# A change to a kernel

A Trainium2 kernel in raw Bass. Each change is traced through the code before it is run; then its result is given, and at the end why.

## The inputs

From the reference program:

~~~python
D_MODEL = 1024
BATCH = 1
SEQ = 256
DEPTH = 2
HEAD_DIM = 64
V_DIM = 2 * HEAD_DIM
ATTN_W = D_MODEL // 2
N_HEADS = ATTN_W // V_DIM
QK_W = N_HEADS * 2 * HEAD_DIM
CONV_W = D_MODEL // 2
CONV_K = 3
N_CONV_GROUPS = 8
D_FF = (((8 * D_MODEL) // 3 + 255) // 256) * 256
NUM_BUCKETS = 32
MAX_EXACT = NUM_BUCKETS // 2
MAX_DISTANCE = 128
Q_BLOCK = 128
NORM_EPS = 1e-6
SUBLN_EPS = 1e-5
COL_SIZES = (QK_W, QK_W, ATTN_W, CONV_W, CONV_W, CONV_W, D_MODEL, D_MODEL)
IN_COLS = sum(COL_SIZES)
kernel_name = "hybrid_diffattn_shortconv_macaron"
_drawn_inputs = setup_inputs
def setup_inputs(seed: int = 0) -> dict:
    key = jax.random.key(seed)
    ks = jax.random.split(key, 24)
    nrm = lambda k, shape, fan_in, s=1.0: jax.random.normal(k, shape, jnp.float32) * (s * fan_in ** -0.5)
    gain = lambda k, shape: 1.0 + 0.05 * jax.random.normal(k, shape, jnp.float32)
    return {
        "x": jax.random.normal(ks[0], (BATCH, SEQ, D_MODEL), jnp.float32),
        "norm_ffn1_g": gain(ks[1], (DEPTH, D_MODEL)),
        "ffn1_w_gate": nrm(ks[2], (DEPTH, D_MODEL, D_FF), D_MODEL),
        "ffn1_w_up": nrm(ks[3], (DEPTH, D_MODEL, D_FF), D_MODEL),
        "ffn1_w_down": nrm(ks[4], (DEPTH, D_FF, D_MODEL), D_FF),
        "norm_mix_g": gain(ks[5], (DEPTH, D_MODEL)),
        "w_in": nrm(ks[6], (DEPTH, D_MODEL, IN_COLS), D_MODEL),
        "lambda_q1": 0.1 * jax.random.normal(ks[7], (DEPTH, HEAD_DIM), jnp.float32),
        "lambda_k1": 0.1 * jax.random.normal(ks[8], (DEPTH, HEAD_DIM), jnp.float32),
        "lambda_q2": 0.1 * jax.random.normal(ks[9], (DEPTH, HEAD_DIM), jnp.float32),
        "lambda_k2": 0.1 * jax.random.normal(ks[10], (DEPTH, HEAD_DIM), jnp.float32),
        "subln_g": gain(ks[11], (DEPTH, V_DIM)),
        "rel_bias": 0.5 * jax.random.normal(ks[12], (NUM_BUCKETS, N_HEADS), jnp.float32),
        "conv_w": nrm(ks[13], (DEPTH, CONV_K, CONV_W), CONV_K),
        "w_branch_attn": nrm(ks[14], (DEPTH, ATTN_W, D_MODEL), ATTN_W),
        "w_branch_conv": nrm(ks[15], (DEPTH, CONV_W, D_MODEL), CONV_W),
        "w_out": nrm(ks[16], (DEPTH, D_MODEL, D_MODEL), D_MODEL),
        "norm_ffn2_g": gain(ks[17], (DEPTH, D_MODEL)),
        "ffn2_w_gate": nrm(ks[18], (DEPTH, D_MODEL, D_FF), D_MODEL),
        "ffn2_w_up": nrm(ks[19], (DEPTH, D_MODEL, D_FF), D_MODEL),
        "ffn2_w_down": nrm(ks[20], (DEPTH, D_FF, D_MODEL), D_FF),
        "final_g": gain(ks[21], (D_MODEL,)),
    }
def setup_inputs(seed=0):
    import zlib
    import numpy as np
    out = dict(_drawn_inputs(seed))
    spreads = {}
    factors = {'lambda_q2': 5.733}
    for name, (base, spread) in spreads.items():
        noise = np.random.default_rng([zlib.crc32(name.encode()), seed]).standard_normal(out[name].shape)
        drawn = base * np.exp(spread * noise) if base else spread * noise
        out[name] = __import__('jax').numpy.asarray(drawn.astype(out[name].dtype))
    for name, factor in factors.items():
        out[name] = (out[name] * factor).astype(out[name].dtype)
    return out
~~~

## The kernel

This version passes the check below. Parts that the changes do not touch are left out, as marked.

~~~python
import math
from contextlib import ExitStack, contextmanager
import numpy as np
import concourse.bass as bass
from concourse import mybir
F32 = mybir.dt.float32
F32R = mybir.dt.float32r
ACT = mybir.ActivationFunctionType
ALU = mybir.AluOpType
AX = mybir.AxisListType
P = 128
D_MODEL, SEQ, DEPTH = 1024, 256, 2
# ... lines 13 to 18 left out
CONV_K = 3
D_FF = (((8 * D_MODEL) // 3 + 255) // 256) * 256
NUM_BUCKETS = 32
MAX_EXACT = NUM_BUCKETS // 2
MAX_DISTANCE = 128
NORM_EPS = 1e-6
SUBLN_EPS = 1e-5
MASKED = -1.0e30
KT = D_MODEL // P
FT = D_FF // P
QT = SEQ // P
PAIR = 2
COLS = PAIR * P
# ... lines 32 to 38 stand in the diff
HALF = D_MODEL // 2
LAST_K = UK * COLS // HALF
LAST_UNITS = FT // LAST_K
LAST_COLS = HALF // 2
ACT_COLS = 448
VK = UK * COLS // ATTN_W
CONV_T = CONV_W // P
HEAD_ITERS = N_HEADS
VALUE_COL = 2 * QK_W
CONV_COLS = tuple(2 * QK_W + ATTN_W + n * CONV_W for n in range(3))
GATE_COL = 2 * QK_W + ATTN_W + 3 * CONV_W
GATE_SETS = 2 * D_MODEL // (2 * COLS)
BRANCH_ITERS = KT // PAIR // 2
OUT_UNITS = KT // (UK * COLS // HALF)
GK = UK * COLS // (2 * COLS)
GU_UNITS = KT // GK
# ... lines 55 to 88 left out
def loop(eng, n, per, first=0):
    with eng.Fori(first, n) as i:
        before = {c: (c.fixed - first * step, c.moving) for c, step in per.items()}
        for c, step in per.items():
            c.fixed, c.moving = c.fixed - first * step, c.moving + i * step
# ... lines 94 to 98 left out
def wait(eng, *pairs):
    for _, value in pairs:
        if not isinstance(value, int):
            eng.compute_val(value)
    for sem, value in pairs:
        eng.wait_ge(sem, value)
def trunk(nc, x, norm_ffn1_g, ffn1_w_gate, ffn1_w_up, ffn1_w_down, norm_mix_g, w_in,
# ... lines 106 to 108 left out
    with ExitStack() as ctx:
# ... lines 110 to 113 left out
        def sem(name):
            return ctx.enter_context(nc.semaphore(name))
        raw = sb("raw", [RING, UK, COLS])
        w_hi = sb("w_hi", [RING, UK, COLS], F32R)
        w_lo = sb("w_lo", [RING, UK, COLS], F32R)
        x_tok = sb("x_tok", [QT, D_MODEL])
        xm = sb("xm", [KT, 2 * SEQ], F32R)
# ... lines 121 to 127 left out
        y_tok = x_tok
# ... lines 129 to 158 left out
        KEYS = SEQ + P
# ... lines 160 to 180 left out
        first_g = sb("first_g", [KT])
# ... lines 182 to 199 left out
        rows_dram = nc.dram_tensor("rows_scratch", (N_HEADS, BIAS_LEN), F32, kind="Internal").ap()
        bias_rows = proj[:, 0:2 * N_HEADS, :].rearrange("p k n -> p (k n)")[:, 0:N_HEADS * BIAS_LEN] \
            .rearrange("p (h m) -> p h m", h=N_HEADS)
        bias_dram = nc.dram_tensor("bias_scratch", (N_HEADS, P * BIAS_LEN), F32, kind="Internal").ap()
        acc = [psum(f"acc{s}", [PAIR, 2 * SEQ]) for s in range(ACCS)]
        score = psum("score", [2, 2 * SEQ])
        mixed = psum("mixed", [2, 2 * SEQ])
        ps_c, ps_d = mixed[:, 0, :], mixed[:, 1, :]
        side = [score[:, 0, :], score[:, 1, :], ps_c, ps_d]
        prob_t_ps = ps_c[:, 0:KEYS]
        pv_ps = ps_d[:, SEQ:SEQ + QT * V_DIM].rearrange("p (t d) -> p t d", t=QT)
        rstd_ps = ps_c[:, 0:SEQ]
        gain_ps = acc[1][:, 1, 0:KT]
# ... lines 213 to 218 stand in the diff
            "gain_loaded", "pars_loaded", "lam_loaded", "table_loaded"))
        bias_stored, bias_loaded, out_stored = sem("bias_stored"), sem("bias_loaded"), sem("out_stored")
        hi_split = sem("hi_split")
        hid_turned, hid_out = sem("hid_turned"), sem("hid_out")
        hid_back = [sem(f"hid_back{b}") for b in range(2)]
        set_by_token, set_turned, set_out = sem("set_by_token"), sem("set_turned"), sem("set_out")
        proj_ready, x_back = sem("proj_ready"), sem("x_back")
        conv_back = [sem(f"conv_back{n}") for n in range(3)]
        attn_blocks, attn_out, attn_back = sem("attn_blocks"), sem("attn_out"), sem("attn_back")
        gate_back = [sem(f"gate_back{g}") for g in range(GATE_SETS)]
        lo_split = sem("lo_split")
        used = sem("used")
        acc_copied = sem("acc_copied")
# ... lines 232 to 234 left out
        x_new, squared, xm_hi, xm_lo = (sem(n) for n in ("x_new", "squared", "xm_hi", "xm_lo"))
# ... lines 236 to 249 left out
        y_by_act, y_by_dve, gain_halved = sem("y_by_act"), sem("y_by_dve"), sem("gain_halved")
        attn_ms_ready, attn_inv_ready, attn_scaled, attn_turned, attn_gained, attn_hi = (sem(n) for n in (
            "attn_ms_ready", "attn_inv_ready", "attn_scaled", "attn_turned", "attn_gained", "attn_hi"))
        mix_lo, conv_ready, conv_hi = sem("mix_lo"), sem("conv_ready"), sem("conv_hi")
        gates_done, merged_ready, merged_hi, merged_lo = (sem(n) for n in (
            "gates_done", "merged_ready", "merged_hi", "merged_lo"))
        vec_step, act_step = sem("vec_step"), sem("act_step")
        ident_zeroed, ident_ready, ones_ready = sem("ident_zeroed"), sem("ident_ready"), sem("ones_ready")
        x_turned, lam_multiplied, lam_summed, lam_exped = (sem(n) for n in (
            "x_turned", "lam_multiplied", "lam_summed", "lam_exped"))
        gain_turned, gain_ready, table_cast = sem("gain_turned"), sem("gain_ready"), sem("table_cast")
        rows_stored, rows_loaded = sem("rows_stored"), sem("rows_loaded")
        x_first, places_loaded = sem("x_first"), sem("places_loaded")
# ... lines 263 to 268 stand in the diff
            return v.rearrange("(k p) -> p k", p=P)
        def tokens_last(v):
            return v.rearrange("p (a k t n) -> p k t a n", a=QUARTERS, k=PAIR, t=QT)
        def in_quarters(v):
            return v.rearrange("p k (t a n) -> p k t a n", t=QT, a=QUARTERS)
        def set_by_channel(v):
            return v.rearrange("p (j a k t n) -> p j k t a n", j=2, a=QUARTERS, k=PAIR, t=QT)
        def gate_tile(n):
            return (KT + 4 * n) % (2 * KT)
        def cols_of(c):
            return slice(c * HALF, (c + 1) * HALF)
        block = ctx.enter_context(nc.Block())
        @block.sync
        def _(sp):
            split = Count(1)
            slot = [0]
            def load(src):
                s = slot[0] % RING
                middle = src.shape[1] // 2
                halves = src[:, 0:middle], src[:, middle:]
                for half in halves:
                    sp.lower_ap_dma(half)
                wait(sp, (lo_split, split.now))
                sp.dma_start(raw[:, s, 0:middle, :], halves[0]).then_inc(loaded[s], 16)
                sp.dma_start(raw[:, s, middle:2 * middle, :], halves[1]).then_inc(loaded[s], 16)
                split.add()
# ... lines 295 to 301 stand in the diff
                for half in halves:
# ... lines 303 to 314 stand in the diff
                    for u in range(GU_UNITS):
                        gate_up_unit(wg, wu, l, i * COLS, u)
            def rows(w, l):
                return w[bass.ds(l, 1)].rearrange("o (k p) n -> p (o k) n", p=P)
            def quarter(w, l, col, n):
                load(rows(w, l)[:, n * UK:(n + 1) * UK, col:col + COLS])
            def by_token(w, l, col, units=range(KT // VK)):
                for k in (u * VK for u in units):
                    s = slot[0] % RING
                    wait(sp, (lo_split, split.now))
                    for n in range(VK):
                        sp.dma_start(by_rows(raw[:, s, :, :], VK)[:, n:n + 1, :], rows(w, l)[
                            :, k + n:k + n + 1, col:col + HALF]).then_inc(loaded[s], 16)
                    split.add()
                    slot[0] += 1
            def down(w, l):
                for c in range(2):
                    for k in range(0, FT, LAST_K):
                        s = slot[0] % RING
                        wait(sp, (lo_split, split.now))
                        for n in range(LAST_K):
                            sp.dma_start(by_rows(raw[:, s, :, :], LAST_K)[:, n:n + 1, :], rows(w, l)[
                                :, k + n:k + n + 1, cols_of(c)]).then_inc(loaded[s], 16)
                        split.add()
                        slot[0] += 1
            def load_x(part_at, sem_at):
                sp.dma_start(x_tok[:, :, part_at],
                             x[0].rearrange("(t p) d -> p t d", p=P)[:, :, part_at]).then_inc(sem_at, 16)
            def first_units(u):
                if u == 0:
                    load_x(slice(COLS, 2 * COLS), x_loaded[0])
                if u == 1:
                    load_x(slice(2 * COLS, D_MODEL), x_loaded[1])
            load_x(slice(0, COLS), x_first)
            for l in range(DEPTH):
                gate_up(ffn1_w_gate, ffn1_w_up, l, None if l else first_units)
                down(ffn1_w_down, l)
                for j in range(2):
                    quarter(w_in, l, j * COLS, 0)
                by_token(w_in, l, VALUE_COL, range(0, 2))
                for j in range(2):
                    quarter(w_in, l, j * COLS, 1)
# ... lines 357 to 359 left out
                for n in range(2):
                    quarter(w_in, l, QK_W + COLS, n)
                for col in CONV_COLS:
                    by_token(w_in, l, col)
                for g in range(GATE_SETS):
                    by_token(w_in, l, GATE_COL + gate_tile(g) * P)
                with loop(sp, BRANCH_ITERS, {split: 4}) as i:
                    for w in (w_branch_conv, w_branch_attn):
                        for j in range(2):
                            load(rows(w, l)[:, :, bass.ds(i * (2 * COLS) + j * COLS, COLS)])
# ... lines 370 to 373 left out
            for t in range(QT):
                sp.wait_ge(y_by_dve, t + 1)
                sp.dma_start(out[0, t * P:(t + 1) * P, ACT_COLS:], y_tok[:, t, ACT_COLS:]).then_inc(out_stored, 16)
            sp.wait_ge(out_stored, 16 * 2 * QT)
        @block.gpsimd
        def _(pool):
# ... lines 380 to 398 left out
            def shuffles(first=0):
                for k in range(first, GU_ITERS):
# ... lines 401 to 409 left out
            def half_written(to, j):
# ... lines 411 to 413 left out
                for a in range(QUARTERS):
                    pool.dma_start(to.rearrange("(b i) (j a f) -> j a i b f", b=QUARTERS, j=2, a=QUARTERS)[j, a],
                                   set_turned_at[j][a * QUARTER:(a + 1) * QUARTER, :].rearrange(
                                       "i (b f) -> i b f", b=QUARTERS)).then_inc(set_out, 16)
            def shuffle_set(to, back_at, back_sem):
                half_written(to, 0)
                half_written(to, 1)
                pool.wait_ge(set_out, sets_out.now)
                pool.dma_start(back_at, to).then_inc(back_sem, 16)
# ... lines 423 to 456 left out
            for s in range(2):
                last = nc.gpsimd.tensor_tensor(lam_prod[:, s, :], lam_rows[:, 2 * s, :], lam_rows[:, 2 * s + 1, :],
                                               ALU.mult)
# ... lines 460 to 471 left out
            for l in range(DEPTH):
                nc.gpsimd.tensor_scalar(pars[:, l, P_SUBLN:P_SUBLN + 1], pars[:, l, P_SUBLN:P_SUBLN + 1],
                                        1.0 - lambda_init(l), None, ALU.mult).then_inc(pars_ready, 1)
# ... lines 475 to 501 left out
        def _(act):
# ... lines 503 to 519 left out
            def hi(tiles=UK):
                s = slot[0] % RING
                wait(act, (loaded[s], loads.now + 32), (used, split.now + 1))
                nc.scalar.copy(w_hi[:, s, 0:tiles, :], raw[:, s, 0:tiles, :]).then_inc(hi_split, 1)
# ... lines 524 to 527 left out
            def copy_acc(units):
# ... lines 529 to 531 left out
                nc.scalar.copy(acc_lo[s][:, :, :], acc[s][:, :, SEQ:2 * SEQ]).then_inc(acc_copied, 1)
# ... lines 533 to 538 left out
            def square_of(c, t):
                nc.scalar.activation(square[:, QT * c + t, :], x_tok[:, t, cols_of(c)], ACT.Square, scale=D_MODEL ** -0.5,
                                     accum_out=norm_sums[:, c, t:t + 1]).then_inc(squared, 1)
            def rounded_x(c, gains):
                for p in (2 * c, 2 * c + 1):
                    turns.add()
                    wait(act, (x_turned, turns.now))
                    for k in range(PAIR):
                        kt = p * PAIR + k
                        last = nc.scalar.activation(xm[:, kt, 0:SEQ], turned_x[p % 2][:, k * SEQ:(k + 1) * SEQ],
                                                    ACT.Copy, scale=cur[:, gains + kt:gains + kt + 1])
                    last.then_inc(xm_hi, 1)
            def rounded_half(j, gains):
# ... lines 552 to 555 left out
                for k in range(PAIR):
                    kt = j * PAIR + k
                    last = nc.scalar.activation(xm[:, kt, 0:SEQ].rearrange("p (t a n) -> p t a n", t=QT, a=QUARTERS),
                                                set_by_channel(x_raw)[:, j, k], ACT.Copy,
                                                scale=cur[:, gains + kt:gains + kt + 1])
                last.then_inc(xm_hi, 1)
# ... lines 562 to 568 left out
            def last_down():
                for u in range(LEAD, 2 * LAST_UNITS):
# ... lines 571 to 577 left out
                    if u - LEAD - LAST_UNITS - 1 in range(QT):
                        t = u - LEAD - LAST_UNITS - 1
                        wait(act, (y_ready, t + 1))
                        nc.scalar.activation(square[:, t, :], y_tok[:, t, cols_of(0)],
                                             ACT.Square, scale=D_MODEL ** -0.5,
                                             accum_out=out_sums[:, 0, t:t + 1]).then_inc(y_squared, 1)
                def last_squares(n, t, cols):
                    wait(act, (y_ready, QT + n))
                    nc.scalar.activation(acc_lo[t][:, :, :].rearrange("p k n -> p (k n)")[:, cols.start - HALF:cols.stop - HALF],
                                         y_tok[:, t, cols], ACT.Square, scale=D_MODEL ** -0.5,
# ... lines 588 to 592 left out
                def stored(t):
                    wait(act, (out_rstd_ready, t + 1), (y_first_gained, t + 1))
                    nc.scalar.activation(y_tok[:, t, 0:ACT_COLS], y_gained[:, t, 0:ACT_COLS], ACT.Copy,
                                         scale=out_rstd[:, t:t + 1]).then_inc(y_by_act, 1)
# ... lines 597 to 606 left out
            def rounded(kt, b, moving=False):
# ... lines 608 to 612 left out
                nc.scalar.copy(in_quarters(hm[:, at(kt), 0:SEQ]), tokens_last(back[b])).then_inc(hid_hi, 1)
            def silu_of_set(*needs, units=GU_UNITS):
                units_done.add(units)
                wait(act, (used, units_done.now), (acc_summed, sets.now + ACCS), *needs)
                for t in range(QT):
                    nc.scalar.activation(silu[:, t, :], acc[sets.fixed % ACCS][:, t, 0:COLS], ACT.Silu,
                                         scale=rstd_tok[:, t:t + 1]).then_inc(silu_done, 1)
# ... lines 620 to 648 left out
            def ffn(gains, next_gains, first=False, last=False):
                if first:
# ... lines 651 to 665 left out
                def gate_up(kt, b, moving, units=GU_UNITS):
# ... lines 667 to 671 left out
                    rounded(kt, b, moving)
                gate_up(0, 0, False, GU_UNITS if first else 2)
# ... lines 674 to 679 left out
                if first:
                    bias_copy()
                if last:
                    last_down()
                    return
                sets.add(2)
                units_done.add(2 * LAST_UNITS)
                for n in range(2 * LAST_UNITS):
                    hi()
                    if n == HID_LAST_BUT_ONE:
                        rounded((GU_ITERS - 2) * PAIR, 1)
                    if n == HID_LAST:
                        rounded((GU_ITERS - 1) * PAIR, 0)
                    if n == X_SQUARED:
                        squares(0)
                    if n - X_ROUNDED in range(2):
# ... lines 696 to 701 stand in the diff
                act.wait_ge(x_turned, p + 1)
                for k in range(PAIR):
                    last = nc.scalar.activation(xm[:, p * PAIR + k, 0:SEQ], turned_x[p][:, k * SEQ:(k + 1) * SEQ],
# ... lines 705 to 711 stand in the diff
            split.add()
            slot[0] += 1
            hi()
            pair_hi(1)
            hi()
            pair_hi(2)
            pair_hi(3)
            for l in range(DEPTH):
                ffn(P_NEXT, P_MIX, first=l == 0)
                def set_of_tokens(*needs):
                    units_done.add(GU_UNITS)
                    wait(act, (used, units_done.now), (acc_summed, sets.now + ACCS), (set_turned, 2 * turned_sets.now),
                         *needs)
                    turned_sets.add()
                    for t in range(QT):
                        nc.scalar.activation(set_tok[:, :, :, t], acc[sets.fixed % ACCS][:, t, :].rearrange(
                            "p (q k n) -> p q k n", q=2, k=PAIR), ACT.Copy, scale=rstd_tok[:, t:t + 1]).then_inc(set_by_token, 1)
# ... lines 729 to 745 left out
                for t in range(QT):
                    nc.scalar.activation(v_tok[:, t, :], score[:, t, :], ACT.Copy,
                                         scale=rstd_tok[:, t:t + 1]).then_inc(v_scaled, 1)
# ... lines 749 to 796 left out
                for h in range(N_HEADS):
                    for t in range(QT):
                        n = h * QT + t
                        last = nc.scalar.activation(attn[:, h, t, :], attn[:, h, t, :], ACT.Copy,
                                                    scale=attn_rstd[:, n:n + 1])
                last.then_inc(attn_scaled, 1)
                wait(act, (conv_in_ready, layers.now))
                for t in range(CONV_T):
                    tap = P_CONV + (CONV_K - 1) * CONV_T + t
                    last = nc.scalar.activation(conv[:, t, :], conv_in[:, t, :], ACT.Copy, scale=cur[:, tap:tap + 1])
# ... lines 807 to 817 left out
                nc.scalar.activation(attn[:, :, :, :].rearrange("p h t (a n) -> p (h t) a n", a=QUARTERS),
                                     attn_back_at.rearrange("p (a m n) -> p m a n", a=QUARTERS, m=N_HEADS * QT),
                                     ACT.Copy, scale=cur[:, P_SUBLN:P_SUBLN + 1]).then_inc(attn_gained, 1)
# ... lines 821 to 856 left out
        def _(dve):
# ... lines 858 to 878 left out
            def lo(tiles=UK):
                s = slot[0] % RING
                wait(dve, (hi_split, split.now + 1))
                nc.vector.tensor_tensor(w_lo[:, s, 0:tiles, :], raw[:, s, 0:tiles, :], w_hi[:, s, 0:tiles, :],
# ... lines 883 to 885 left out
            def sum_acc():
# ... lines 887 to 890 left out
                nc.vector.tensor_tensor(sums[s][:, :, :], acc[s][:, :, 0:SEQ], acc_lo[s][:, :, :],
# ... lines 892 to 900 left out
            def new_x(c, factor, units):
                bank = acc[sets.fixed % ACCS]
# ... lines 903 to 905 left out
                for t in range(QT):
                    x_at = x_tok[:, t, cols_of(c)]
                    nc.vector.scalar_tensor_tensor(out=x_at, in0=bank[:, t, :], scalar=factor, in1=x_at, op0=ALU.mult,
# ... lines 909 to 911 left out
            def remainder_x(c, gains):
                for p in (2 * c, 2 * c + 1):
                    pair.add()
                    wait(dve, (xm_hi, pair.now))
                    for k in range(PAIR):
                        kt = p * PAIR + k
                        last = nc.vector.scalar_tensor_tensor(
                            out=xm[:, kt, SEQ:2 * SEQ], in0=turned_x[p % 2][:, k * SEQ:(k + 1) * SEQ],
                            scalar=cur[:, gains + kt:gains + kt + 1], in1=xm[:, kt, 0:SEQ].bitcast(F32),
                            op0=ALU.mult, op1=ALU.subtract)
                    last.then_inc(xm_lo, 1)
            def turn_half(j):
                wait(dve, (set_out, sets_out.now))
                for k in range(PAIR):
                    col = (j * PAIR + k) * P
                    last = nc.vector.transpose(
                        set_turned_at[j].rearrange("p (b k t n) -> p k b t n", b=QUARTERS, k=PAIR, t=QT)[:, k],
                        x_tok[:, :, col:col + P].rearrange("p t (b n) -> p b t n", b=QUARTERS))
# ... lines 930 to 932 left out
            def remainder_half(j, gains):
                pair.add()
                wait(dve, (xm_hi, pair.now))
                for k in range(PAIR):
                    kt = j * PAIR + k
                    for t in range(QT):
                        hi_at, lo_at = (xm[:, kt, a + t * P:a + (t + 1) * P].rearrange("p (a n) -> p a n", a=QUARTERS)
                                        for a in (0, SEQ))
                        last = nc.vector.scalar_tensor_tensor(
                            out=lo_at, in0=set_by_channel(x_raw)[:, j, k, t], scalar=cur[:, gains + kt:gains + kt + 1],
                            in1=hi_at.bitcast(F32), op0=ALU.mult, op1=ALU.subtract)
# ... lines 944 to 950 left out
            def refine(result, start, square):
                t = newton[:, 0:square.shape[1]]
                own(nc.vector.scalar_tensor_tensor(out=t, in0=start, scalar=-0.5, in1=start, op0=ALU.mult,
                                                   op1=ALU.mult))
                own(nc.vector.tensor_tensor(t, t, square, ALU.mult))
                own(nc.vector.scalar_tensor_tensor(out=result, in0=t, scalar=1.5, in1=start, op0=ALU.add,
                                                   op1=ALU.mult))
# ... lines 958 to 961 left out
            def hid_of_set(b):
                bank = acc[sets.fixed % ACCS]
# ... lines 964 to 966 left out
                for t in range(QT):
                    wait(dve, (silu_done, QT * (silus.now - 1) + t + 1))
                    last = nc.vector.scalar_tensor_tensor(
                        out=hid_by_tile[:, :, t], in0=bank[:, t, COLS:].rearrange("p (k n) -> p k n", k=PAIR),
                        scalar=rstd_tok[:, t:t + 1], in1=silu[:, t, :].rearrange("p (k n) -> p k n", k=PAIR),
                        op0=ALU.mult, op1=ALU.mult)
# ... lines 973 to 977 left out
            def remainder(kt, b, moving=False):
                hidden.add()
                h_at = hm[:, at(kt), :]
# ... lines 981 to 986 left out
            def last_down():
                stage = split.now - LEAD + RING
                wait(dve, (gain_all_loaded, 16))
                nc.vector.tensor_scalar(gain_all, gain_all, -0.5, None, ALU.mult).then_inc(gain_halved, 1)
                def new_y(t, cols, bank):
                    y_at = y_tok[:, t, cols]
                    nc.vector.scalar_tensor_tensor(out=y_at, in0=acc[(sets.fixed + bank) % ACCS][:, t, 0:cols.stop - cols.start],
                                                   scalar=0.5, in1=y_at, op0=ALU.mult,
                                                   op1=ALU.add).then_inc(y_ready, 1)
                def gained(t, cols):
                    return nc.vector.tensor_tensor(y_gained[:, t, cols], y_tok[:, t, cols], gain_all[:, cols], ALU.mult)
# ... lines 998 to 1015 left out
                def root_step(t, row, sums):
                    ms, start, now, to = (v[:, t:t + 1] for v in (out_ms, out_inv, out_step, out_rstd))
# ... lines 1018 to 1020 left out
                    own(nc.vector.scalar_tensor_tensor(out=now, in0=start, scalar=ms, in1=start, op0=ALU.mult,
                                                       op1=ALU.mult))
                    nc.vector.scalar_tensor_tensor(out=to, in0=now, scalar=-3.0, in1=start, op0=ALU.add,
                                                   op1=ALU.mult).then_inc(out_rstd_ready, 1)
                    wait(dve, (out_rstd_ready, t + 1))
                def scaled_by_rstd(t, cols):
                    return nc.vector.tensor_scalar(y_tok[:, t, cols], y_gained[:, t, cols], out_rstd[:, t:t + 1], None,
                                                   ALU.mult)
                first, second = slice(HALF, HALF + LAST_COLS), slice(HALF + LAST_COLS, D_MODEL)
# ... lines 1030 to 1043 left out
                own(gained(1, first))
                root_step(1, 2, QT + 3)
                y_at = y_tok[:, 1, second]
                nc.vector.scalar_tensor_tensor(out=y_at, in0=y_at, scalar=out_rstd[:, 1:2], in1=gain_all[:, second],
                                               op0=ALU.mult, op1=ALU.mult)
# ... lines 1049 to 1071 left out
            def ffn(factor, gains, next_gains, new_layer=None, last=False, first=False):
                if first:
# ... lines 1074 to 1088 left out
                def gate_up(kt, b, moving):
# ... lines 1090 to 1094 left out
                    remainder(kt, b, moving)
# ... lines 1096 to 1104 left out
                if first:
# ... lines 1106 to 1119 left out
                        remainder((GU_ITERS - 1) * PAIR, 0)
                    if n - X_BLOCKS in range(2):
                        turn_half(n - X_BLOCKS)
                    if n - X_ROUNDED in range(2):
                        remainder_half(n - X_ROUNDED, next_gains)
            dve.sem_inc(used, RING)
            dve.sem_inc(lo_split, RING)
            dve.sem_inc(acc_summed, ACCS)
            dve.sem_inc(pv_read, 1)
            dve.wait_ge(gain_turned, 1)
            nc.vector.tensor_copy(first_g[:, :], gain_ps).then_inc(gain_ready, 1)
            def pair_lo(p):
                dve.wait_ge(xm_hi, p + 1)
# ... lines 1133 to 1143 stand in the diff
            lo()
            pair_lo(2)
            lo()
            pair_lo(3)
            pair.add(XPAIRS)
            for l in range(DEPTH):
                ffn(0.5, P_NEXT, P_MIX, l, first=l == 0)
                def turn_set():
                    turned_sets.add()
                    wait(dve, (set_by_token, QT * turned_sets.now))
                    dve.sem_inc(acc_summed, 1)
                    sets.add()
                    for j in range(2):
# ... lines 1157 to 1161 left out
                def projected(n, summed):
                    nc.vector.tensor_tensor(proj[:, at(n * PAIR), :], summed, wide(rstd[:, :]),
                                            ALU.mult).then_inc(proj_ready, 1)
                next_units(0.5, P_MIX)
                nc.vector.tensor_tensor(rstd_rows[:, :, :], ident[:, :].unsqueeze(1).to_broadcast([P, QT, P]),
                                        rstd_tok[:, :].unsqueeze(2).to_broadcast([P, QT, P]),
                                        ALU.mult).then_inc(rstd_masked, 1)
# ... lines 1169 to 1174 left out
                own(nc.vector.tensor_scalar(rstd[:, :], rstd_ps, float(D_MODEL), None, ALU.mult))
# ... lines 1176 to 1185 left out
                for h in range(HEAD_ITERS):
# ... lines 1187 to 1189 left out
                    own(nc.vector.scalar_tensor_tensor(out=logits[:, :, :], in0=score[:, :, 0:KEYS],
                                                       scalar=HEAD_DIM ** -0.5, in1=b_at, op0=ALU.mult,
# ... lines 1192 to 1194 left out
                    nc.vector.tensor_scalar(neg_max[:, :, :], row_max[:, :, :], -1.0, None,
                                            ALU.mult).then_inc(max_ready, 1)
# ... lines 1197 to 1200 left out
                    own(nc.vector.tensor_scalar(lam_inv[:, :], row_inv[:, :, 1], lam[:, l:l + 1], None, ALU.mult))
                    for t, (a, b) in enumerate(((SEQ, KEYS), (0, SEQ))):
                        own(nc.vector.tensor_scalar(expo[:, 1, a:b], expo[:, 1, a:b], lam_inv[:, t:t + 1], None,
                                                    ALU.mult))
                        last = nc.vector.scalar_tensor_tensor(
                            out=prob[:, a:b], in0=expo[:, 0, a:b], scalar=row_inv[:, t, 0:1], in1=expo[:, 1, a:b],
                            op0=ALU.mult, op1=ALU.subtract)
# ... lines 1208 to 1213 left out
                def taps(k):
                    d = CONV_K - 1 - k
                    for t in range(CONV_T):
                        tap = P_CONV + k * CONV_T + t
                        last = nc.vector.scalar_tensor_tensor(
                            out=conv[:, t, d:], in0=conv_in[:, t, 0:SEQ - d], scalar=cur[:, tap:tap + 1],
                            in1=conv[:, t, d:], op0=ALU.mult, op1=ALU.add)
# ... lines 1221 to 1224 left out
                for j in range(2):
                    last = nc.vector.tensor_tensor(
                        in_quarters(conv_in[:, j * PAIR:(j + 1) * PAIR, :]), set_by_channel(conv_raw[1])[:, j],
                        set_by_channel(conv_raw[2])[:, j], ALU.mult)
# ... lines 1229 to 1231 left out
                nc.vector.tensor_scalar(attn_ms[:, :], attn_sq[:, :], 1.0 / V_DIM, SUBLN_EPS,
                                        ALU.mult, ALU.add).then_inc(attn_ms_ready, 1)
# ... lines 1234 to 1252 left out
                for j in range(2):
                    c_at = in_quarters(conv[:, j * PAIR:(j + 1) * PAIR, :])
                    last = nc.vector.tensor_tensor(c_at, c_at, set_by_channel(conv_raw[0])[:, j], ALU.mult)
# ... lines 1256 to 1268 left out
                merge_sets = [score, mixed, acc[sets.fixed % ACCS], acc[(sets.fixed + 1) % ACCS]]
                with loop(dve, BRANCH_ITERS, {split: 4, sets: 4, branch_pairs: 2, gated: 2}) as i:
                    before = split.now - LEAD + RING
                    for g in range(2):
                        gated.add()
                        for j in range(2):
# ... lines 1275 to 1281 left out
                            if g == 0:
                                wait(dve, (lo_split, split.now + RING))
                                take(p_at, merge_sets[n], g_at, ALU.mult, before + (n + 1))
                            else:
                                take(sums[j][:, :, :], merge_sets[n], g_at, ALU.mult, before + (n + 1))
# ... lines 1287 to 1306 left out
        def _(pe):
# ... lines 1308 to 1310 left out
            adds = Count()
            hidden = Count()
            head = Count()
            layers = Count()
            mixes = Count()
            branch_pairs = Count()
            slot = [0]
            def by_rows(v, n):
                return v.rearrange("p (k h) n -> p k (h n)", k=n)
            def x_of(kt, t, x=xm):
                return (x[:, kt, a + t * P:a + (t + 1) * P] for a in (0, SEQ))
            def first_products(s, u, lo_x):
                wh = by_rows(w_hi[:, u, :, :], GK)
# ... lines 1324 to 1331 stand in the diff
            def first_remainders(s, u):
                wl = by_rows(w_lo[:, u, :, :], GK)
                wait(pe, (lo_split, u + 1 + RING))
                for t in range(QT):
                    for k in range(GK):
                        xh, _ = x_of(u * GK + k, t)
                        mm = nc.tensor.matmul(s[:, t, :], xh, wl[:, k], start=False, stop=(u, k) == (GU_UNITS - 1, GK - 1),
                                              skip_group_check=True)
                mm.then_inc(used, 1)
                unit.add()
                slot[0] += 1
            def gate_up_unit(s, u, x=xm, made=xm_lo, count=pairs):
                r = slot[0] % RING
                wh, wl = by_rows(w_hi[:, r, :, :], GK), by_rows(w_lo[:, r, :, :], GK)
                wait(pe, (made, count.now - (XPAIRS - 1 - u)), (hi_split, unit.now + 1), (lo_split, unit.now + 1 + RING))
                for t in range(QT):
                    for k in range(GK):
                        xh, xl = x_of(u * GK + k, t, x)
                        nc.tensor.matmul(s[:, t, :], xh, wh[:, k], start=not u and not k, stop=False, skip_group_check=True)
                        nc.tensor.matmul(s[:, t, :], xl, wh[:, k], start=False, stop=False, skip_group_check=True)
                        mm = nc.tensor.matmul(s[:, t, :], xh, wl[:, k], start=False, stop=(u, k) == (GU_UNITS - 1, GK - 1),
                                              skip_group_check=True)
                mm.then_inc(used, 1)
                unit.add()
                slot[0] += 1
            def multiply(banks, x_tiles, first, last, *needs, halves=True):
                r = slot[0] % RING
                wait(pe, *needs, (hi_split, unit.now + 1), (lo_split, unit.now + 1 + RING))
                ends = len(x_tiles) - 1
                for k, x in enumerate(x_tiles):
                    for m in range(PAIR):
                        cols = slice(m * P, (m + 1) * P)
                        if halves:
                            nc.tensor.matmul(banks[:, m, :], w_hi[:, r, k, cols], x[:, 0:2 * SEQ],
                                             start=first and k == 0, stop=False, skip_group_check=True)
                        else:
                            for at_x in (0, SEQ):
                                nc.tensor.matmul(banks[:, m, 0:SEQ], w_hi[:, r, k, cols], x[:, at_x:at_x + SEQ],
                                                 start=first and k == 0 and at_x == 0, stop=False,
                                                 skip_group_check=True)
                    for m in range(PAIR):
                        cols = slice(m * P, (m + 1) * P)
                        mm = nc.tensor.matmul(banks[:, m, 0:SEQ], w_lo[:, r, k, cols], x[:, 0:SEQ],
                                              start=False, stop=last and k == ends, skip_group_check=True)
                mm.then_inc(used, 1)
                unit.add()
                slot[0] += 1
            def new_set(banks=None, ahead=ACCS):
                banks = acc[sets.fixed % ACCS] if banks is None else banks
# ... lines 1381 to 1383 left out
            def turn_x(c):
                adds.add(QT)
                wait(pe, (x_new, adds.now))
                for p in (2 * c, 2 * c + 1):
                    for k in range(PAIR):
                        kt = p * PAIR + k
                        for t in range(QT):
                            col = (k * QT + t) * P
                            mm = nc.tensor.transpose(turned_x[p % 2][:, col:col + P], x_tok[:, t, kt * P:(kt + 1) * P],
                                                     ident[:, :])
                    mm.then_inc(x_turned, 1)
# ... lines 1395 to 1404 left out
            def gate_up():
                s = new_set()
                for u in range(GU_UNITS):
                    gate_up_unit(s, u)
            def next_gate_up():
                banks = [new_set(), None]
                for i, u in SET_STARTS:
# ... lines 1412 to 1414 left out
                    gate_up_unit(banks[i], u)
            def down(last=False):
                def three(bank, r, u, t, width=slice(0, HALF), apart=False):
                    for k in range(LAST_K):
                        kt = u * LAST_K + k
                        wh, wl = (w[:, r, :, :].rearrange("p (k h) n -> p k (h n)", k=LAST_K)[:, k, width]
                                  for w in (w_hi, w_lo))
                        xh, xl = (hm[:, kt, a + t * P:a + (t + 1) * P] for a in (0, SEQ))
                        nc.tensor.matmul(bank, xh, wh, start=not k if apart else kt == 0, stop=False,
                                         skip_group_check=True)
                        nc.tensor.matmul(bank, xl, wh, start=False, stop=False, skip_group_check=True)
                        mm = nc.tensor.matmul(bank, xh, wl, start=False, stop=kt == FT - 1, skip_group_check=True)
                    return mm
                s = None
                for c in range(2):
                    first, s = s, new_set()
                    apart = RING if c and last else 0
                    for u in range(LAST_UNITS):
                        r = slot[0] % RING
                        wait(pe, (hid_lo, hidden.now - (FT - (u + 1) * LAST_K) // PAIR), (hi_split, unit.now + 1),
                             (lo_split, unit.now + 1 + RING))
                        mm = three(s[:, 0, :], r, u, 0)
# ... lines 1437 to 1440 left out
                    if apart:
                        mm.then_inc(last_block, 1)
# ... lines 1443 to 1447 left out
                        three(first[:, 1, 0:LAST_COLS], r, u, 1, slice(LAST_COLS, HALF), True).then_inc(last_block, 1)
            def ffn(first=False, last=False):
                if first:
# ... lines 1451 to 1458 left out
                if first:
# ... lines 1460 to 1462 left out
                                     onehot_r[0:2 * NUM_BUCKETS, :], start=True, stop=True).then_inc(bias_spread, 1)
                hidden.add(GU_ITERS)
                down(last)
                adds.add(QT)
                pairs.add(XPAIRS)
            def warm(n):
                for _ in range(n):
                    nc.tensor.matmul(warm_ps, mean_ones[:, :], mean_ones[:, :], start=True, stop=True)
            def turn_pairs(*pairs_at):
                for b in pairs_at:
                    pe.wait_ge((x_first, x_loaded[0], x_loaded[1], x_loaded[1])[b], 16)
                    for k in range(2):
# ... lines 1475 to 1488 stand in the diff
            for l in range(DEPTH):
                ffn(l == 0)
                banks = [new_set(), None]
                def quarter(j, n):
                    multiply(banks[j], [xm[:, n * UK + k, :] for k in range(UK)], n == 0, n == 1,
                             (xm_lo, pairs.now - (1 - n) * UK // PAIR))
                quarter(0, 0)
                banks[1] = new_set()
                quarter(1, 0)
                turn_x(1)
                gate_up_unit(score, 0)
                gate_up_unit(score, 1)
                quarter(0, 1)
# ... lines 1502 to 1508 left out
                gate_up_unit(score, 2)
                gate_up_unit(score, 3)
# ... lines 1511 to 1513 left out
                def first_by_token():
                    gate_up_unit(new_set(), 0)
                def others_by_token():
                    for u in range(1, GU_UNITS):
                        gate_up_unit(acc[(sets.fixed - 1) % ACCS], u)
                def scores(h):
# ... lines 1520 to 1523 left out
                    for sm in range(2):
# ... lines 1525 to 1527 left out
                        mm = nc.tensor.matmul(score[:, sm, SEQ:KEYS], q[:, 0:P], k[:, 0:P], start=True, stop=True)
                    mm.then_inc(scored, 1)
# ... lines 1530 to 1539 left out
                for h in range(HEAD_ITERS):
# ... lines 1541 to 1544 left out
                    for b in range(KEYS // P):
                        mm = nc.tensor.transpose(prob_t_ps[:, b * P:(b + 1) * P], prob[:, b * P:(b + 1) * P],
                                                 ident[:, :])
                    mm.then_inc(prob_turned, 1)
# ... lines 1549 to 1558 left out
                merge_sets = [score, mixed, acc[sets.fixed % ACCS], acc[(sets.fixed + 1) % ACCS]]
                with loop(pe, BRANCH_ITERS, {unit: 4, sets: 4}):
                    for n in range(2):
                        for j in range(2):
                            multiply(new_set(merge_sets[2 * n + j], len(merge_sets)), [mix[:, (1 - n) * UK + k, :] for k in range(UK)], True, True,
                                     (mix_lo, mixes.now - 1 + n), halves=False)
                branch_pairs.add(XPAIRS)
                for c in range(2):
                    s = new_set()
                    for u in range(OUT_UNITS):
                        gate_up_unit(s, u, merged, merged_lo, branch_pairs)
# ... lines 1570 to 1573 left out
_INS = ["x", "norm_ffn1_g", "ffn1_w_gate", "ffn1_w_up", "ffn1_w_down", "norm_mix_g", "w_in", "lambda_q1",
# ... lines 1575 to 1591 left out
~~~

## The check

Each version is built for the chip and then run in the instruction-level simulator with its race detector on. The run must end, and the outputs must be finite and agree with the reference within bounds. A version can fail by a data race, a semaphore race, a deadlock, NaN or inf, wrong values, a read of memory that it has not written, or a refusal by the build. The simulator fills memory that was never written with NaN and refuses most reads of bytes that still belong to an earlier tile.

## Change 1, to the kernel above

~~~diff
--- before.py
+++ after.py
@@ -32,7 +32,7 @@
 UK = 4
 RING = 4
 LEAD = 3
-WARM, WARM_MORE = 5, 5
+WARM, WARM_GAIN, WARM_MORE = 5, 2, 5
 ACCS = 2
 IN_COLS = 2 * QK_W + ATTN_W + 3 * CONV_W + 2 * D_MODEL
 GU_ITERS = FT // PAIR
@@ -213,6 +213,7 @@
         warm_ps = acc[1][:, 0, 0:P]
         turned_x = [ps_c, ps_d, score[:, 0, :], score[:, 1, :]]
         spread = side[0]
+        second_turned = acc[1][:, 1, SEQ:2 * SEQ]
         loaded = [sem(f"loaded{s}") for s in range(RING)]
         x_loaded = [sem(f"x_loaded{b}") for b in range(2)]
         gain_loaded, pars_loaded, lam_loaded, table_loaded = (sem(n) for n in (
@@ -263,6 +264,7 @@
         table_ready, bias_spread, bias_rows_ready = sem("table_ready"), sem("bias_spread"), sem("bias_rows_ready")
         bias_copied, lam_diffed = sem("bias_copied"), sem("lam_diffed")
         lam_ready, hi_half = sem("lam_ready"), sem("hi_half")
+        first_turned, first_hi = sem("first_turned"), sem("first_hi")
         def wide(v):
             return v.unsqueeze(1).to_broadcast([P, PAIR, SEQ])
         def columns(v):
@@ -295,7 +297,7 @@
                 slot[0] += 1
             def by_rows(v, n):
                 return v.rearrange("p (k h) n -> p k (h n)", k=n)
-            def gate_up_unit(wg, wu, l, col, u):
+            def gate_up_unit(wg, wu, l, col, u, up=True):
                 s = slot[0] % RING
                 to = by_rows(raw[:, s, :, :], GK)
                 halves = [rows(w, l)[:, u * GK:(u + 1) * GK, bass.ds(col, COLS)] for w in (wg, wu)]
@@ -303,12 +305,13 @@
                     sp.lower_ap_dma(half)
                 wait(sp, (lo_split, split.now))
                 sp.dma_start(to[:, :, 0:COLS], halves[0]).then_inc(loaded[s], 16)
-                sp.dma_start(to[:, :, COLS:], halves[1]).then_inc(loaded[s], 16)
+                if up:
+                    sp.dma_start(to[:, :, COLS:], halves[1]).then_inc(loaded[s], 16)
                 split.add()
                 slot[0] += 1
             def gate_up(wg, wu, l, first=None):
                 for i, u in [(i, u) for i in range(2) for u in range(GU_UNITS)] if first else SET_STARTS:
-                    gate_up_unit(wg, wu, l, i * COLS, u)
+                    gate_up_unit(wg, wu, l, i * COLS, u, not (first and i == u == 0))
                     if first and not i:
                         first(u)
                 with loop(sp, GU_ITERS, {split: GU_UNITS}, 2) as i:
@@ -696,6 +699,8 @@
                         rounded_half(n - X_ROUNDED, next_gains)
             act.dma_start(gain_rows[0:KT, :], norm_ffn1_g[0].rearrange("(k p) -> k p", p=P)) \
                 .then_inc(gain_loaded, 16)
+            act.dma_start(raw[:, 0, :, :].rearrange("p (k h) n -> p k (h n)", k=GK)[:, :, COLS:],
+                          ffn1_w_up[0].rearrange("(k p) n -> p k n", p=P)[:, 0:GK, 0:COLS]).then_inc(loaded[0], 16)
             act.wait_ge(ones_ready, 2)
             have_table(ACT.Silu)
             def pair_hi(p):
@@ -705,7 +710,9 @@
                                                 ACT.Copy, scale=first_g[:, p * PAIR + k:p * PAIR + k + 1])
                 last.then_inc(xm_hi, 1)
             act.wait_ge(gain_ready, 1)
-            pair_hi(0)
+            act.wait_ge(first_turned, 1)
+            nc.scalar.activation(xm[:, 0, 0:SEQ], turned_x[0][:, 0:SEQ], ACT.Copy,
+                                 scale=first_g[:, 0:1]).then_inc(first_hi, 1)
             act.wait_ge(loaded[0], 32)
             for half, done in ((slice(0, UK // 2), hi_half), (slice(UK // 2, UK), hi_split)):
                 nc.scalar.copy(w_hi[:, 0, half, :], raw[:, 0, half, :]).then_inc(done, 1)
@@ -1133,11 +1140,15 @@
                 for k in range(PAIR):
                     t = p * PAIR + k
                     last = nc.vector.scalar_tensor_tensor(
-                        out=xm[:, t, SEQ:2 * SEQ], in0=turned_x[p][:, k * SEQ:(k + 1) * SEQ],
+                        out=xm[:, t, SEQ:2 * SEQ], in0=second_turned if t == 1 else turned_x[p][:, k * SEQ:(k + 1) * SEQ],
                         scalar=first_g[:, t:t + 1], in1=xm[:, t, 0:SEQ].bitcast(F32), op0=ALU.mult,
                         op1=ALU.subtract)
                 last.then_inc(xm_lo, 1)
             dve.wait_ge(gain_ready, 1)
+            dve.wait_ge(x_turned, 1)
+            nc.vector.tensor_scalar(xm[:, 1, 0:SEQ], second_turned, first_g[:, 1:2], None,
+                                    ALU.mult).then_inc(xm_hi, 1)
+            dve.wait_ge(first_hi, 1)
             pair_lo(0)
             lo()
             pair_lo(1)
@@ -1324,8 +1335,10 @@
                 for k in range(GK):
                     if lo_x:
                         pe.wait_ge(xm_lo, u + 1)
+                    elif u or k:
+                        wait(pe, (xm_hi, u + 1), (hi_split, u + 1))
                     else:
-                        wait(pe, (xm_hi, u + 1), (hi_split, u + 1) if u or k else (hi_half, 1))
+                        wait(pe, (first_hi, 1), (hi_half, 1))
                     for t in range(QT):
                         nc.tensor.matmul(s[:, t, :], tuple(x_of(u * GK + k, t))[lo_x], wh[:, k],
                                          start=not u and not k and not lo_x, stop=False, skip_group_check=True)
@@ -1475,14 +1488,19 @@
                         for t in range(QT):
                             col = (k * QT + t) * P
                             kt = 2 * b + k
-                            mm = nc.tensor.transpose(turned_x[b][:, col:col + P], x_tok[:, t, kt * P:(kt + 1) * P],
+                            to = second_turned[:, t * P:(t + 1) * P] if kt == 1 else turned_x[b][:, col:col + P]
+                            mm = nc.tensor.transpose(to, x_tok[:, t, kt * P:(kt + 1) * P],
                                                      ident[:, :])
+                        if kt == 0:
+                            mm.then_inc(first_turned, 1)
                     mm.then_inc(x_turned, 1)
             pe.wait_ge(ones_ready, 1)
             warm(WARM)
             pe.wait_ge(ident_ready, 1)
             pe.wait_ge(gain_loaded, 16)
             nc.tensor.transpose(gain_ps, gain_rows[0:KT, :], ident[0:KT, 0:KT]).then_inc(gain_turned, 1)
+            warm(WARM_GAIN)
+            pe.wait_ge(gain_ready, 1)
             turn_pairs(0)
             warm(WARM_MORE)
             pairs.add(XPAIRS)
~~~

### Trace

1. The diff, hunk by hunk.
   - Constants: `WARM_GAIN = 2`.
   - PSUM: `second_turned = acc[1][:, 1, SEQ:2 * SEQ]`, fp32 columns 256 to 511 of the second bank of `acc[1]`.
   - Semaphores: `first_turned` and `first_hi`.
   - SP: `gate_up_unit` gains `up`. For the very first unit only the gate half of `raw[:, 0]` is issued.
   - ACT: it issues the up half of slot 0 with `loaded[0]` += 16. `pair_hi(0)` becomes one activation on tile 0 with `first_hi`.
   - DVE: a `tensor_scalar` makes `xm[:, 1, 0:SEQ]` and increments `xm_hi`. `pair_lo` reads `second_turned` for t == 1.
   - PE: `first_products` waits on `first_hi` for its first tile. Tile 1 is transposed into `second_turned`. `warm(WARM_GAIN)` and a wait on `gain_ready` come before `turn_pairs(0)`.

2. Does the split first load still fill slot 0? UK = 4, COLS = 256 and GK = 2, so `raw[:, 0]` viewed by rows is [128, 2, 512]. SP writes columns 0:256 from the gate weights. ACT writes 256: from `ffn1_w_up[0]` rows (k p), k 0..1, columns 0:256. The removed half was `rows(wu, 0)[:, 0:2, 0:256]`, the same elements. `not (first and i == u == 0)` is False only for l = 0, i = 0, u = 0, since `first` is None for l = 1. Every other unit issues both halves, so the 32 expected per fill stands.

3. Can `act.wait_ge(loaded[0], 32)` pass early with two queues feeding one semaphore? The Trainium skill (DMA page) says an intermediate count tells nothing and that a shared semaphore can be filled by another DMA's increments. Here only two DMAs of 16 can be in flight on `loaded[0]`, and 32 needs both complete. The next fill of slot 0 is behind SP's wait on `lo_split`. Its split.now of 5 exceeds the initial RING = 4, so DVE's first `lo()` must finish, which follows `hi_split`, which follows the wait for 32. `out_stored` likewise reaches 16*2*QT although SP itself contributes QT stores, so part of its increments come from elsewhere.

4. Is the unguarded ACT write to `raw[:, 0]` safe? SP's own wait there is `lo_split` >= 1, given by DVE's initial increment of 4, so it protects nothing. The printed setup aliases lie in `proj`, not in `raw`. The two halves are disjoint columns.

5. Bank of `gain_ps`. `gain_ps` is `acc[1][:, 1, 0:8]`, in the same 2 KiB bank as `second_turned`. DVE reads `gain_ps` in the `tensor_copy` to `first_g`. Could PE write tile 1 into that bank during the copy? `pe.wait_ge(gain_ready, 1)` stands before `turn_pairs(0)`, and `gain_ready` rides on that copy. The two added warm matmuls run before this wait, but they write `acc[1][:, 0, 0:P]`, the other bank. `warm(WARM_MORE)` also stays there while DVE reads `second_turned`.

6. Transposes of pair 0. k = 0: t = 0, 1 go to `ps_c` columns 0:128 and 128:256, and the last carries `first_turned`. k = 1: t = 0, 1 go to `second_turned` columns 0:128 and 128:256, and the last carries `x_turned`. ACT reads `ps_c` while PE writes the `acc[1]` bank: different banks. For b >= 1, kt is 2 or more, so the destinations are the old ones. `kt` is assigned before both tests of it.

7. DVE order. It waits for `gain_ready` (own write of `first_g`) and `x_turned` >= 1, then writes `xm[:, 1, 0:SEQ]` from PSUM, one PSUM tensor input and a [P, 1] fp32 scalar. The output is F32R, as DVE already writes in `xm` remainders. It waits for `first_hi` >= 1, so ACT has finished reading `ps_c` and writing `xm[:, 0, 0:SEQ]`. `pair_lo(0)` waits for `xm_hi` >= 1, which covers the read of its own fresh tile 1. Its two instructions each read one PSUM tensor and one SBUF tensor. ACT and DVE are therefore never on `ps_c` together.

8. Values. Tile 1's high part is x*g rounded to F32R, and the remainder subtracts that stored value from x*g. The same gain column `first_g[:, 1:2]` is used in both, so the split still sums to x*g.

9. PE consumption. u = 0, k = 0 waits for `first_hi` 1 and `hi_half` 1: tile 0 and the first half of `w_hi[:, 0]`, which is row block 0 with gate and up columns. u = 0, k = 1 waits for `xm_hi` 1 and `hi_split` 1. u = 1 waits for 2, u = 3 for 4. The `lo_x` pass waits for `xm_lo` >= u + 1. All writes to the tiles used are covered.

10. `xm_hi` now has two producers: DVE once, then ACT for pairs 1, 2, 3. Could ACT's `pair_hi(1)` increment come before DVE's and meet the waits for 1? ACT reaches it after `first_hi`, slot 0's copies, `hi()` for unit 1 (`loaded[1]`, and `used`, pre-credited by RING), then `x_turned` >= 2. None of the ACT waits names DVE's product. The link must run through PE: `turn_pairs(1)` gives `x_turned` = 2. If it is issued after `first_products(s, 0, False)`, PE has already waited for `xm_hi` >= 1 when only DVE could have supplied it, and the order is fixed. The calls to `turn_pairs` for 1 to 3 stand in omitted lines, not beside `turn_pairs(0)`. SP's order (unit 0, x columns of pair 1, unit 1) and DVE's `pair_lo(0)`, `lo()`, `pair_lo(1)` fit products first, then the turn. The printed lines do not settle it and show no fault.

11. When is `second_turned` overwritten? With the set counter at 0 the first set is `acc[0]` (the counter's start is left out). The second set, i = 1, uses `acc[1]`. PE does unit products with the low x of unit 0 first, behind `xm_lo` >= 1, which is DVE's last read of `second_turned`. The second set's `start` then overwrites with fresh bits, so nothing that the transposes left is accumulated upon.

12. Cycles. PE waits for `gain_ready`, from DVE after `gain_turned`, which PE issued earlier. ACT waits for `gain_ready` and `first_turned`. DVE waits for `x_turned` 1 and `first_hi` 1, neither needing later DVE work. PE's `first_products` needs DVE's `xm_hi`, which precedes `lo()`. No loop closes. Totals stay at four for `x_turned`, `xm_hi` and `xm_lo`, so later counters (`turns`, `pair`) still agree. Two more semaphores are few against the 256 on the core, of which some are reserved.

13. Weighing. The riskiest new access is tile 1 in the gain's bank, closed by `pe.wait_ge(gain_ready, 1)`. The remaining doubt is the two-producer `xm_hi`, which PE's wait for `xm_hi` 1 before turning pair 1 would order. The version should pass; if it fails, a semaphore race on `xm_hi` is the likely form.

Verdict before the run: it passes the check (chance of passing: 75 in 100).

### Result

The version passed the check. It also gave the right result on a Trainium2 chip.

## Why change 1 passed

A near version failed with a data race:

~~~text
PsumBankConflict: PSUM bank conflict (core 0): Activation READ(mixed) and the earlier PE WRITE(mixed) both use PSUM bank 6, partitions 0-31, and nothing orders them: the earlier instruction is PE instruction #12 and engine Activation is only synchronized with PE instructions through #10.
Prior Instruction I-5228 :  PE Matmult out=[dt.float32@mixed_set+384:[[1024, 128], [1, 128]]] in=[dt.float32@ident_set:[[128, 128], [1, 128]], dt.float32@x_tok_set+1152:[[2048, 128], [1, 128]]] start_tensor_calc=True stop_tensor_calc=True is_transpose=True tile_size=(128, 128) tile_position=(0, 0)  update:S[x_turned]++1
[cut]
~~~

From that version to this one:

~~~diff
--- before.py
+++ after.py
@@ -214,4 +214,5 @@
         turned_x = [ps_c, ps_d, score[:, 0, :], score[:, 1, :]]
         spread = side[0]
+        second_turned = acc[1][:, 1, SEQ:2 * SEQ]
         loaded = [sem(f"loaded{s}") for s in range(RING)]
         x_loaded = [sem(f"x_loaded{b}") for b in range(2)]
@@ -1140,5 +1141,5 @@
                     t = p * PAIR + k
                     last = nc.vector.scalar_tensor_tensor(
-                        out=xm[:, t, SEQ:2 * SEQ], in0=turned_x[p][:, k * SEQ:(k + 1) * SEQ],
+                        out=xm[:, t, SEQ:2 * SEQ], in0=second_turned if t == 1 else turned_x[p][:, k * SEQ:(k + 1) * SEQ],
                         scalar=first_g[:, t:t + 1], in1=xm[:, t, 0:SEQ].bitcast(F32), op0=ALU.mult,
                         op1=ALU.subtract)
@@ -1146,5 +1147,5 @@
             dve.wait_ge(gain_ready, 1)
             dve.wait_ge(x_turned, 1)
-            nc.vector.tensor_scalar(xm[:, 1, 0:SEQ], turned_x[0][:, SEQ:2 * SEQ], first_g[:, 1:2], None,
+            nc.vector.tensor_scalar(xm[:, 1, 0:SEQ], second_turned, first_g[:, 1:2], None,
                                     ALU.mult).then_inc(xm_hi, 1)
             dve.wait_ge(first_hi, 1)
@@ -1488,5 +1489,6 @@
                             col = (k * QT + t) * P
                             kt = 2 * b + k
-                            mm = nc.tensor.transpose(turned_x[b][:, col:col + P], x_tok[:, t, kt * P:(kt + 1) * P],
+                            to = second_turned[:, t * P:(t + 1) * P] if kt == 1 else turned_x[b][:, col:col + P]
+                            mm = nc.tensor.transpose(to, x_tok[:, t, kt * P:(kt + 1) * P],
                                                      ident[:, :])
                         if kt == 0:
@@ -1499,4 +1501,5 @@
             nc.tensor.transpose(gain_ps, gain_rows[0:KT, :], ident[0:KT, 0:KT]).then_inc(gain_turned, 1)
             warm(WARM_GAIN)
+            pe.wait_ge(gain_ready, 1)
             turn_pairs(0)
             warm(WARM_MORE)
~~~

The easy break is pair 0's two tiles sharing a bank. ACT now starts on tile 0 after `first_turned`, while PE is still transposing tile 1. The near version sent tile 1 to `turned_x[0]`, that is `ps_c` columns 256:512. Its message shows this: PE instruction #12 writes `mixed_set+384` from `x_tok_set+1152`, which is tile 1 with t = 1. Activation is synchronized only through #10, which likely is the transpose carrying `first_turned`. The columns are disjoint, but the PSUM page says two engines must be ordered per bank and quadrant, not per address.

The passing version sends tile 1 to `second_turned` in `acc[1][:, 1]`, so ACT's read of `ps_c` meets no PE write there. DVE reads both parts of tile 1 from that place. DVE's read of tile 0 in `ps_c` follows `dve.wait_ge(first_hi, 1)`.

The new place shares a bank with `gain_ps`, which DVE copies to `first_g`. `pe.wait_ge(gain_ready, 1)` stands before `turn_pairs(0)`, and that copy increments `gain_ready`, so PE writes tile 1 into the bank only afterwards. A version with the new place and without this wait was not run.

The trace in hindsight. Step 6 decided it, by finding ACT on `ps_c` and PE on the `acc[1]` bank; step 5 closed the bank shared with the gain. Step 10 left the two producers of `xm_hi` open because the `turn_pairs` calls for pairs 1 to 3 are left out; the passing run settles that doubt for the checker. Step 11 also leaned on left-out lines for the order of the first products and the counter's start, and step 4 on aliases of `raw` that are only partly printed. Recounted: `x_turned` 4, `xm_hi` 1 + 3 = 4, `xm_lo` 4, and two DMAs of 16 give the 32 on `loaded[0]`.

To carry over. When a change lets one engine read the first part of a PSUM result before the producer has finished the rest, check that the rest goes to another bank or quadrant, and that every earlier access by another engine to that bank and quadrant, read or write, is ordered before it.
